# A change to a kernel

A Trainium2 kernel in raw Bass. Each change is traced through the code before it is run; then its result is given, and at the end why.

## The inputs

From the reference program:

~~~python
D_MODEL = 1024
BATCH = 1
SEQ = 256
DEPTH = 1
DEC_BATCH = 8
DEC_SEQ = 4
PAST_LEN = 1024
PAGE_SIZE = 128
MLA_HEADS = 8
MLA_NOPE = 64
MLA_ROPE = 32
MLA_V = 64
Q_LORA = 384
KV_LORA = 256
MLA_SCALE = (MLA_NOPE + MLA_ROPE) ** -0.5
DSA_HEADS = 8
DSA_KV_HEADS = 2
DSA_HEAD_DIM = 64
DSA_SCALE = DSA_HEAD_DIM ** -0.5
IDX_HEADS = 8
IDX_DIM = 64
IDX_ROPE = 32
IDX_TOPK_MAX = 256
IDX_W_SCALE = (IDX_HEADS * IDX_DIM) ** -0.5
REL_BUCKETS = 32
REL_MAX_DIST = 128
PEER_HEADS = 8
PEER_NKEYS = 128
PEER_EXPERTS = PEER_NKEYS * PEER_NKEYS
PEER_QDIM = 256
PEER_HALF = PEER_QDIM // 2
PEER_TOPK = 16
PEER_CHUNK = 256
ROPE_THETA = 10000.0
NORM_EPS = 1e-6
Q_BLOCK = 128
SPLITS = (Q_LORA, KV_LORA, MLA_ROPE, DSA_HEADS * DSA_HEAD_DIM, DSA_KV_HEADS * DSA_HEAD_DIM,
          DSA_KV_HEADS * DSA_HEAD_DIM, IDX_HEADS * IDX_DIM, IDX_DIM, IDX_HEADS)
D_IN = sum(SPLITS)
MIX_WIDTH = MLA_HEADS * MLA_V + DSA_HEADS * DSA_HEAD_DIM
kernel_name = 'hybrid_mla_dsa_peer_step'
~~~

The reference program's inputs, by name, type and shape:

~~~text
x_prompt: float32 [1, 256, 1024]
x_sample: float32 [8, 4, 1024]
cache_ckv: float32 [1, 80, 128, 256]
cache_krope: float32 [1, 80, 128, 32]
cache_k: float32 [1, 80, 128, 2, 64]
cache_v: float32 [1, 80, 128, 2, 64]
cache_kidx: float32 [1, 80, 128, 64]
page_table: int32 [8, 8]
rel_bias: float32 [32, 8]
g_attn: float32 [1, 1024]
w_in: float32 [1, 1024, 2024]
g_q: float32 [1, 384]
w_uq: float32 [1, 384, 768]
g_kv: float32 [1, 256]
w_uk: float32 [1, 256, 8, 64]
w_uv: float32 [1, 256, 8, 64]
w_out: float32 [1, 1024, 1024]
g_ffn: float32 [1, 1024]
w_pq: float32 [1, 1024, 2048]
peer_keys: float32 [1, 8, 2, 128, 128]
peer_u: float32 [1, 16384, 1024]
peer_v: float32 [1, 16384, 1024]
g_final: float32 [1024]
~~~

## The kernel

This version passes the check below. Parts that the changes do not touch are left out, as marked.

~~~python
import math
from contextlib import ExitStack
import numpy as np
import concourse.bass as bass
from concourse import mybir
F32 = mybir.dt.float32
U32 = mybir.dt.uint32
I32 = mybir.dt.int32
ALU = mybir.AluOpType
ACT = mybir.ActivationFunctionType
AX = mybir.AxisListType
DM, SEQ, NB, NT, PAST, PAGE = 1024, 256, 8, 4, 1024, 128
NPG = PAST // PAGE
NH, NOPE, ROPE, VD = 8, 64, 32, 64
# ... lines 15 to 19 left out
EPS = 1e-6
# ... lines 21 to 26 left out
P = [128, 128, NB * NT]
ROW0 = [0, 128, 256]
SPL = [QL, KVL, ROPE, NH * HD, KG * HD, KG * HD, NH * IDX, IDX, NH]
OFF = [sum(SPL[:i]) for i in range(len(SPL))]
O_CQ, O_CKV, O_KR, O_QB, O_KB, O_VB, O_QI, O_KI, O_WI = OFF
DIN = sum(SPL)
ZC = [512, 512, 512, DIN - 1536]
SK = PAST + NB * NT
UC = [(0, 512), (512, 512), (1024, NB * NT)]
# ... lines 36 to 42 stand in the diff
NRING = 6
# ... lines 44 to 50 stand in the diff
GELU_LAG, SUM_LAG, V_LAG = 3, 8, 5
W_IN, W_PQ, W_HEADS, W_PROMPT, W_INDEX, W_MID = 1, 2, 4, 5, 4, {"m": 3, "d": 2}
GB, GRP, BLK, SUB = 4, 2, 256, 4
# ... lines 54 to 56 left out
SLOTS = [128, 128, 32]
BASE = [sum(SLOTS[:t]) for t in range(3)]
FRONT = 5 * W_IN + 4 * W_HEADS + 8 * W_PQ + 16 * CHOOSE
# ... lines 60 to 65 stand in the diff
def build(nc, inp, cst, out, scr_b, scr_d, scr_s, scr_z1, scr_z2):
    ctx = ExitStack()
    with ctx:
        def sb(name, shape, dt=F32):
            return ctx.enter_context(nc.sbuf_tensor(name, shape, dt))
        def sem(name):
            return ctx.enter_context(nc.semaphore(name))
        ident = sb("ident", [128, 128])
        ropet = sb("ropet", [128, 3, 64])
        wide_c = sb("wide_consts", [128, WIDE_C])
        tri, sel32, sel64 = wide_c[:, 0:256], wide_c[:, 256:288], wide_c[:, 288:288 + WIDE]
        iota16 = wide_c[:, 352:368]
        newmask, rowsum = (wide_c[:, at:at + GRP * 32].rearrange("p (g c) -> p g c", g=GRP) for at in (368, 432))
        g_attn = sb("g_attn_sb", [128, DM])
        g_ffn = sb("g_ffn_sb", [128, DM])
        g_fin = sb("g_fin_sb", [128, DM])
# ... lines 82 to 95 stand in the diff
        eid = [sb(f"eid{t}", [128, SLOTS[t]], U32) for t in range(3)]
        gate = [sb(f"gate{t}", [128, SLOTS[t]]) for t in range(3)]
        ckv_nat = sb("ckv_nat", [128, 3, KVL])
        v_nat = sb("v_nat", [128, 3, 128])
        ckv_t = sb("ckv_t", [128, 2, 288])
        kk_t = sb("kk_t", [QKD, 288])
        kb_t = sb("kb_t", [128, 288])
        small = sb("small", [128, 128 + NB * NPG])
# ... lines 104 to 110 stand in the diff
        gelus = sb("gelus", [128, RC])
        wts = sb("wts", [128, RC])
        wflat = sb("wring", [128, NW * 8 * CW])
# ... lines 114 to 116 left out
        kr_2 = sb("kr_2", [128, BLK])
        xt_f = sb("xt", [128, 1024])
        xt = [xt_f[:, 0:8 * P[t]].rearrange("p (k n) -> p k n", k=8) for t in range(3)]
        mix_f = sb("mix_t", [128, 1024])
        xn2 = mix_f
        mix_t = [mix_f[:, 0:8 * P[t]].rearrange("p (k n) -> p k n", k=8) for t in range(3)]
        ql_f = sb("ql_t", [128, 2048])
        ql_t = ql_f[:, :].rearrange("p (c h n) -> p c h n", c=2, h=NH)
# ... lines 125 to 129 left out
        shared = sb("shared", [128, SHARED])
        used = [0]
        def carve(base, at, parts, *shape):
            n = int(np.prod(shape))
            a = base[0:parts, at:at + n]
            if len(shape) == 1:
                return a
            names = "abc"[:len(shape)]
            return a.rearrange(f"p ({' '.join(names)}) -> p {' '.join(names)}", **dict(zip(names[1:], shape[1:])))
# ... lines 139 to 160 left out
        kr_t = [xt_2[:, :], shared[:, SHARED - BLK:SHARED], kr_2[:, :]]
# ... lines 162 to 166 left out
        s_s = [region(f"s_s{i}", 128, BLK + 32) for i in range(2)]
        pt_s = [region(f"pt_s{i}", 128, BLK) for i in range(2)]
        pt_n = region("pt_n", 32, 128)
        part = [region(f"part{i}", 128, KVL) for i in range(SUB)]
        whole = region("whole", 128, KVL)
        relu_s = [carve(shared, used[0] - 256 * (5 - 2 * i), 128, 512) for i in range(2)]
        wexp = carve(xt_f, 768, 32, GRP, 128)
        wcol = small[:, 112:112 + GRP]
        ql_s = carve(ql_f, 0, 128, 2, NB, 32)
        i_s = carve(ql_f, 512, 32, SK)
        q_rope_s = carve(ql_f, 1568, 128, GRP, 128)
        qq_s = qq_t[:, 0:2, :].rearrange("p h n -> p (h n)").rearrange("p (b q) -> p b q", q=32)
        o_s = carve(xt_f, 0, 128, 2, NH, 32)
        q_idx_s = carve(xt_f, 0, 128, 4, 64)
        qblk = carve(xt_f, 512, 128, NB, 32)
        used[0] = 0
# ... lines 183 to 193 left out
        cand = ql_f[:, 0:512].rearrange("p (h c) -> p h c", h=2)
        hot = ql_f[:, 512:1024].rearrange("p (s c) -> p s c", c=16)
        lodge = [rows_f[:, 0:4096], rows_f[:, 4096:8192], rows_f[:, 8192:12288], wflat[:, :]]
        LODGED = [[("in", 0), ("out", 0), ("pq", 1)], [("in", 1), ("out", 1), ("pq", 2)], [("in", 2), ("pq", 3)], [("in", 3)]]
        first_pq = [f[:, :].rearrange("p (k c) -> p k c", k=8) for f in (zflat, ql_f)]
# ... lines 199 to 204 stand in the diff
        x_in_sb = [x[0], x[1], shared[0:32, DM:2 * DM]]
        xt_in = [xt[0], rows_f[:, 12288:13312].rearrange("p (k n) -> p k n", k=8), xt_2[:, :].rearrange("p (k n) -> p k n", k=8)]
        hot_u = ql_f[0:32, 0:GU]
        relb = small[0:32, 120:128]
        bias_row = bias_df[0:NH, 0:GU]
        acc = ctx.enter_context(nc.psum_tensor("acc", [128, DM], F32))
        banks = [ctx.enter_context(nc.psum_tensor(f"bank{i}", [128, 512], F32)) for i in range(NRING)]
        bank_full = [sem(f"bank{i}_full") for i in range(NRING)]
        bank_free = [sem(f"bank{i}_free") for i in range(NRING)]
# ... lines 214 to 219 left out
        def full(ins, name):
            ins.then_inc(bank_full[turn[name] % NRING], 1)
        def ready(eng, name):
            n = turn[name]
            eng.wait_ge(bank_full[n % NRING], n // NRING + 1)
            return banks[n % NRING]
# ... lines 226 to 230 left out
        class Signal:
            def __init__(self, name, steps, unit=1):
                self.sem, self.unit, self.sent = sem(name), unit, 0
                self.at = {k: i + 1 for i, k in enumerate(steps)}
            def send(self, ins, step):
                self.sent += 1
                assert self.at[step] == self.sent, (self.at, step)
                ins.then_inc(self.sem, self.unit)
            def wait(self, eng, step):
                eng.wait_ge(self.sem, self.at[step] * self.unit)
        tiles = [0, 1, 2]
        first_in = sem("first_consts_in")
        consts_in = sem("consts_in")
        hot_in, post_in, keys_in = sem("hot_in"), sem("post_consts_in"), sem("keys_in")
        lodge_in = [sem(f"lodge{i}_in") for i in range(4)]
        first_pq_in = sem("first_pq_in")
        z1_out, z2_out, z_in = sem("z1_stored"), sem("z2_stored"), sem("z_loaded")
        small_w_in = sem("small_w_in")
        x_in = [sem(f"x{t}_in") for t in tiles]
        y_out = sem("y_stored")
        w_in_slot = [sem(f"w_slot{i}_in") for i in range(4)]
# ... lines 252 to 255 left out
        page_ids_in = sem("page_ids_in")
        idx_in = [sem(f"index_pages{b}_in") for b in range(2)]
        lat_in = [sem(f"latent_pages{i}_in") for i in range(3)]
        kv_in = [sem(f"kv_pages{i}_in") for i in range(3)]
        scr_d_out, scr_s_out, bias_in = sem("scratch_d_out"), sem("scratch_s_out"), sem("bias_in")
        bias_row_out = sem("bias_row_stored")
        stored_z = sem("stored_z")
# ... lines 263 to 265 left out
        qrope_ready = Signal("qrope_ready", tiles)
        HG = [NH * P[1] * (t + 1) // 512 for t in (0, 1)]
        probs_ready = Signal("probs_ready", [(k, t, g) for t in (0, 1) for k in "md" for g in range(HG[t])])
        STEPS_S = [(k, e) for k in "md" for e in range(STEPS)]
        GROUPS_S = [(k, g) for k in "md" for g in range(GRP)]
        logits_sb = Signal("logits_sb", list(probs_ready.at) + STEPS_S)
        exps_ready = Signal("exps_ready", list(probs_ready.at) + STEPS_S)
        shift_ready = Signal("block_shifts_ready", GROUPS_S)
        factor_ready = Signal("block_factors_ready", GROUPS_S)
        whole_ready = Signal("whole_ready", GROUPS_S)
        queries_ready = sem("sample_queries_ready")
        relu_used = Signal("relu_used", [(t, g) for t in (0, 1) for g in range(HG[t])])
        wexp_ready = Signal("wexp_ready", [0])
        sel_ready = Signal("sel_ready", tiles)
        w_even_used = Signal("w_even_used", [c for c in CHUNKS if c[2] % 2 == 0])
# ... lines 281 to 287 stand in the diff
        slots_ready = sem("slots_ready")
        chain_v, chain_a = sem("vector_chain"), sem("scalar_chain")
        links = {"v": 0, "a": 0}
        def link(eng, ins):
            k, s = {id(nc.vector): ("v", chain_v), id(nc.scalar): ("a", chain_a)}[id(eng)]
            links[k] += 1
            ins.then_inc(s, 1)
            eng.wait_ge(s, links[k])
# ... lines 296 to 298 left out
        def chunk_count(n):
            return 16 * sum(place(m) == place(n) for m in range(n + 1))
# ... lines 301 to 303 left out
            return f.rearrange("p (h k c) -> p h k c", h=2, k=8)
        def lodged(eng, w, c):
# ... lines 306 to 316 stand in the diff
            def __init__(self, name, slot, lag):
                self.slot, self.lag, self.done, self.n = slot, lag, 0, 0
# ... lines 319 to 324 left out
            def advance(self, w):
                self.weight += w
                self.log.append((self.t, w))
# ... lines 328 to 339 left out
        V = nc.vector
        A = nc.scalar
        def mm(o, l, r, start=True, stop=True):
            return T.matmul(o, lhsT=l, rhs=r, start=start, stop=stop, skip_group_check=True)
# ... lines 344 to 346 left out
        def _(pe):
# ... lines 348 to 353 left out
            def z_product(t, c):
                w, b = lodged(pe, "in", c), take(pe, ("z", c, t))
                for k in range(8):
                    i = mm(b[0:P[t], 0:ZC[c]], xt_in[t][:, k, :], w[:, k, 0:ZC[c]], k == 0, k == 7)
                full(i, ("z", c, t))
            def z_product_of_sample(c):
# ... lines 360 to 364 left out
                full(i, ("z2", c))
            def sum_slot(t, n):
                if n % PAIR < PAIR - 1:
                    return
# ... lines 369 to 375 stand in the diff
                for j in range(PAIR):
                    v = u * PAIR + j
                    pe.wait_ge(v_in[v % RV], (v // RV + 1) * 16)
                for c in range(2):
                    for j in range(PAIR):
                        g, m = (WIDE * j, WIDE) if t < 2 else (0, 32)
                        i = mm(acc[g:g + m, c * 512:c * 512 + 512], spread[u % RD][:, j, 0:m],
                               v_ring[(u * PAIR + j) % RV][:, c * 512:c * 512 + 512], False, False)
                i.then_inc(sums_done, 1)
            experts = Experts("PE", sum_slot, SUM_LAG)
            share = experts.share
            def transpose_x(t, what):
                for c in range(2):
                    b = take(pe, (what, t, c))
                    src = xn_in[t] if what == "x" else xn2
# ... lines 391 to 394 left out
            def chunk_wait(key):
# ... lines 396 to 398 left out
            def heads_part(t):
                n, r0 = P[t], ROW0[t]
                cq_ready.wait(pe, t)
# ... lines 402 to 405 left out
                post_ready.wait(pe, t)
# ... lines 407 to 423 left out
                qrope_ready.wait(pe, t)
# ... lines 425 to 453 left out
            def prompt(t):
# ... lines 455 to 466 left out
                def logits(kind, g):
                    if kind == "d" and g == 0:
                        sel_ready.wait(pe, t)
# ... lines 470 to 481 left out
                def probs(n, kind, g):
                    probs_ready.wait(pe, (kind, t, g))
# ... lines 484 to 527 left out
            def sample():
                r0 = ROW0[2]
                new = slice(r0, r0 + 32)
                def group(a, g):
                    return a[:, GB * g:GB * g + GB, :].rearrange("p b q -> p (b q)")
                def index_logits(b):
                    pe.wait_ge(idx_in[b], 16 * 4 * NB)
# ... lines 535 to 557 left out
                def logits(kind, e):
                    g, last = e // SUB, e % SUB == SUB - 1
                    c0 = e % SUB * BLK
# ... lines 561 to 563 left out
                    n, o = k[:, BLK:BLK + 32], k[:, 0:BLK]
                    if kind == "m":
                        if last:
                            mm(n, ident[:, :], newmask[:, g, :], True, False)
                            for c in range(2):
                                mm(n, group(ql_s[:, c, :, :], g), ckv_t[:, c, new], False, False)
                            mm(n, group(qq_s[IDX:QKD, :, :], g), kk_t[IDX:QKD, new], False, True)
                        mm(o, q_rope_s[:, g, :], kr_t[e % 3], True, False)
                        for c in range(2):
                            for q in range(GB):
                                i = mm(k[32 * q:32 * q + 32, 0:BLK], ql_s[:, c, GB * g + q, :], ckp_t[:, q, c, :], False, c == 1)
                    else:
                        if last:
                            mm(n, group(rep, g), i_s[:, PAST:SK], True, False)
                            mm(n, fan[:, :], bias_s[:, PAST:SK], False, False)
                            mm(n, group(qblk, g), kb_t[:, new], False, True)
                        mm(o, group(rep, g), i_s[:, c0:c0 + BLK], True, False)
                        mm(o, fan[:, :], bias_s[:, c0:c0 + BLK], False, False)
                        for q in range(GB):
                            i = mm(k[32 * q:32 * q + 32, 0:BLK].rearrange("p (a b) -> p a b", a=2), qblk[:, GB * g + q, :],
                                   kd_t[e % 3][:, q, :, :], False, True)
                    full(i, (kind + "s", e))
                def turn(kind, e):
                    exps_ready.wait(pe, (kind, e))
# ... lines 588 to 590 left out
                    if e % SUB == SUB - 1:
                        i = tr(k[0:32, BLK:BLK + 128], s_s[e % 2][:, BLK:BLK + 32])
                    full(i, (kind + "spt", e))
                def attend(kind, e):
                    last = e % SUB == SUB - 1
# ... lines 596 to 605 left out
                def fold(kind, g):
                    whole_ready.wait(pe, (kind, g))
# ... lines 608 to 611 left out
                wexp_ready.wait(pe, 0)
# ... lines 613 to 634 left out
                for kind in "md":
                    if kind == "d":
                        sel_ready.wait(pe, 2)
# ... lines 638 to 656 left out
            def wo_product(c, t):
# ... lines 658 to 662 left out
                else:
                    for half in range(2):
                        key = (t, "out", 2 * c + half)
                        w = chunk_wait(key)
# ... lines 667 to 686 left out
            def query_product(c, t):
                n = P[t]
                b = take(pe, ("pq", c, t))
                for q in range(4):
                    w = lodged(pe, "pq", c)[:, q // 2, :, :] if t == 0 else chunk_wait((t, "pq", 2 * c + q // 2))
# ... lines 692 to 709 left out
            xn_ready.wait(pe, 0)
            transpose_x(0, "x")
            read_done(pe, ("x", 0, 1))
            for c in range(4):
# ... lines 714 to 716 left out
                if c in (1, 2):
                    xn_ready.wait(pe, c)
# ... lines 719 to 722 left out
            for t in tiles:
# ... lines 724 to 738 left out
                xn2_ready.wait(pe, t)
# ... lines 740 to 760 left out
        def _(act):
# ... lines 762 to 774 left out
            def keep_z2(c):
                b, last = ready(act, ("z2", c)), ZC[c] - 384
                copy(None, z2_kept[c][0:96, :], b[0:96, 0:128], False)
                copy(("z2", c), z2_kept[c][96:128, 0:last], b[96:128, 0:last])
            def gelu_slot(t, n):
# ... lines 780 to 783 left out
                act.wait_ge(dots_done, n + 1)
                link(A, A.activation(gelus[:, k:k + PAIR], dots[:, k:k + PAIR], ACT.Gelu))
                for i in range(PAIR):
                    g = A.activation(wts[:, k + i:k + i + 1], gelus[:, k + i:k + i + 1], ACT.Copy,
                                     scale=gate[t][:, n - BASE[t] - PAIR + 1 + i:n - BASE[t] - PAIR + 2 + i])
                link(A, g)
                if u >= RD:
                    act.wait_ge(sums_done, u - RD + 1)
                m, sel = (WIDE, sel64) if t < 2 else (32, sel32)
                for i in range(PAIR):
                    g = A.activation(spread[u % RD][:, i, 0:m], sel[:, 0:m], ACT.Copy, scale=wts[:, k + i:k + i + 1])
                g.then_inc(spread_done, 1)
            experts = Experts("Activation", gelu_slot, GELU_LAG)
            share = experts.share
            def root(step, cols=slice(4, 5)):
# ... lines 799 to 804 stand in the diff
                o = xt_in[t] if what == "x" else xt[t]
                for c in range(2):
                    b = ready(act, (what, t, c))
                    copy((what, t, c), o[:, 4 * c:4 * c + 4, :], split(b[:, 0:4 * P[t]], 4, P[t]))
            def heads_part(t):
                n, r0 = P[t], ROW0[t]
# ... lines 811 to 814 left out
                copy(None, kk_t[:, r0:r0 + n], b[0:QKD, 256:256 + n], False)
                copy(("kv", t), kb_t[:, r0:r0 + n], b[:, 384:384 + n])
# ... lines 817 to 823 stand in the diff
                    heads = b[0:n, 0:384].rearrange("p (h d) -> p h d", d=QKD)
                    copy(None, q_nope[0:n, c * 256:(c + 1) * 256].rearrange("p (h d) -> p h d", d=NOPE),
# ... lines 826 to 831 left out
                for c in range(2):
# ... lines 833 to 835 left out
                    else:
                        for rows_, scale in ((slice(0, IDX), 1.0), (slice(IDX, QKD), MLA_SCALE)):
                            copy(("qq", t, c), free(qq_s[rows_, 0, 16 * c:16 * c + 1], (NT, 4), (32, NB), (1, NT)),
# ... lines 839 to 851 left out
            def prompt(t):
# ... lines 853 to 855 left out
                for g in range(HG[t]):
                    b = ready(act, ("idx", t, g))
                    if g >= 2:
                        relu_used.wait(act, (t, g - 2))
                    drained(A.activation(relu[g % 2][:, :], b[:, :], ACT.Relu), ("idx", t, g))
                    share(1)
                act.wait_ge(stored_z, 80 * (t + 1))
                def exps(n, kind, g):
                    logits_sb.wait(act, (kind, t, g))
                    for j in range(hp):
                        s = s_b[n % 2][:, j * nk:(j + 1) * nk]
                        i = A.activation(s, s, ACT.Exp, bias=small[:, 32 + 8 * (n % 2) + j:33 + 8 * (n % 2) + j],
                                         accum_out=small[:, 48 + 8 * (n % 2) + j:49 + 8 * (n % 2) + j])
# ... lines 869 to 902 left out
            def sample():
# ... lines 904 to 911 left out
                def exps(kind, e):
                    w = BLK + 32 * (e % SUB == SUB - 1)
                    logits_sb.wait(act, (kind, e))
# ... lines 915 to 919 left out
                    i = A.activation(s_s[e % 2][:, 0:w], k[:, 0:w], ACT.Exp, bias=small[:, 32 + e:33 + e],
                                     accum_out=small[:, 48 + e:49 + e])
                    exps_ready.send(i, (kind, e))
                    exps_ready.wait(act, (kind, e))
                    drained(A.activation(small[:, 40:41], small[:, 48 + e:49 + e], ACT.Copy), (kind + "s", e))
                def factors(kind, g):
                    shift_ready.wait(act, (kind, g))
                    w = small[:, 64 + SUB * g:64 + SUB * g + SUB]
                    factor_ready.send(A.activation(w, w, ACT.Exp), (kind, g))
                def outputs(kind, e):
                    k = ready(act, (kind + "spt", e))
                    last = e % SUB == SUB - 1
# ... lines 932 to 972 left out
            def gate_exps(t, p):
# ... lines 974 to 976 left out
                A.activation(g, g, ACT.Exp).then_inc(gate_exp, 1)
# ... lines 978 to 993 left out
            for t in tiles:
# ... lines 995 to 1005 left out
                root(("h", t))
# ... lines 1007 to 1010 left out
                if t:
                    share(W_IN)
                    for c in range(4):
# ... lines 1014 to 1018 left out
                        gate_exps(t, c)
                        share(CHOOSE)
# ... lines 1021 to 1027 stand in the diff
                        copy(("pq", part, 0), qp_t[0][:, 2 * h:2 * h + 2, :], split(b[:, 0:256], 2, 128))
                    gate_exps(t, 0)
                    queries(1, t)
# ... lines 1031 to 1033 left out
                    for c in range(4):
# ... lines 1035 to 1037 left out
                        experts.advance(CHOOSE)
                        experts.advance(CHOOSE)
                        gate_exps(t, c + 1)
# ... lines 1041 to 1053 stand in the diff
                    dve.wait_ge(dots_done, BASE[t])
                m = WIDE if t < 2 else 32
                for j in range(PAIR if t < 2 else 1):
                    for q in range(128 // m):
                        i = V.tensor_copy(xr[m * q:m * q + m, j, :], xn2[m * j:m * j + m, :])
# ... lines 1059 to 1061 left out
            def mean_square(src, width, col, junk):
                n = src.shape[0]
                a = small[0:n, col:col + 1]
                link(V, V.tensor_tensor_reduce(out=junk, in0=src, in1=src, scale=1.0, scalar=0.0, op0=ALU.mult,
                                               op1=ALU.add, accum_out=a))
                return V.tensor_scalar(a, a, 1.0 / width, EPS, ALU.mult, ALU.add)
            def norm(src, gain, o, col):
                a = small[0:src.shape[0], col:col + 1]
                return V.scalar_tensor_tensor(out=o, in0=src, scalar=a, in1=gain, op0=ALU.mult, op1=ALU.mult)
            def rms(src, gain, o, step, sig, t):
                square_ready.send(mean_square(src, DM, 4, o), step)
                root_ready.wait(dve, step)
                a = small[0:src.shape[0], 4:5]
                link(V, V.reciprocal(a, a))
                if sig is xn_ready and t == 0:
                    dve.wait_ge(first_in, FIRST_IN)
                sig.send(norm(src, gain, o, 4), t)
                sig.wait(dve, t)
            def rope(t, src, heads, stride, o, o_stride):
                n = P[t]
                cc = free(ropet[0:n, t, 0:1], (0, heads), (1, 32))
                for half in range(2):
                    other = src.offset + 16 * (1 - half)
                    V.tensor_tensor(rope_b[0:n, 0:heads, 16 * half:16 * half + 16],
                                    bass.AP(src.tensor, other, [list(src.ap[0]), [stride, heads], [1, 16]]),
                                    free(ropet[0:n, t, 32 + 16 * half:33 + 16 * half], (0, heads), (1, 16)), ALU.mult)
                link(V, V.tensor_tensor(rope_a[0:n, 0:heads, :], free(src, (stride, heads), (1, 32)), cc, ALU.mult))
                return V.tensor_tensor(free(o, (o_stride, heads), (1, 32)), rope_a[0:n, 0:heads, :],
# ... lines 1090 to 1101 stand in the diff
                    dve.wait_ge(post_in, POST_IN)
                    read_done(dve, ("z", 3, t))
                else:
# ... lines 1105 to 1110 left out
                square_ready.send(mean_square(z_kv, KVL, 1, ckv_nat[0:n, t, :]), ("z", t))
                root_ready.wait(dve, ("z", t))
                link(V, V.reciprocal(small[0:n, 0:2], small[0:n, 0:2]))
                cq_ready.send(norm(z_q, g_q[0:n, :], cqn[0:n, :], 0), t)
                norm(z_kv, g_kv[0:n, :], ckv_nat[0:n, t, :], 1)
# ... lines 1116 to 1133 left out
            def normalise(key, s, width, heads, c):
                exps_ready.wait(dve, key)
# ... lines 1136 to 1143 left out
            def prompt(t):
# ... lines 1145 to 1148 left out
                for g in range(HG[t]):
                    read_done(dve, ("idx", t, g))
                    for j in range(hp):
                        h = g * hp + j
                        i = V.scalar_tensor_tensor(out=iscore[:, 0:nk], in0=relu[g % 2][:, j * nk:(j + 1) * nk],
                                                   scalar=small[:, 16 + h:17 + h], in1=first, op0=ALU.mult, op1=ALU.add)
# ... lines 1155 to 1157 left out
                        else:
                            relu_used.send(i, (t, g))
                            relu_used.wait(dve, (t, g))
                    share(1)
                def best(r):
                    src = iwork[:, 0:nk] if r else iscore[:, 0:nk]
                    link(V, V.max(small[:, 24:32], src))
                    link(V, V.match_replace(out=iwork[:, 0:nk], in_to_replace=small[:, 24:32], in_values=src,
                                            imm_value=TAKEN))
                def selected():
                    link(V, V.tensor_scalar(iscore[:, 0:nk], iwork[:, 0:nk], TAKEN, -NEG, ALU.is_equal, ALU.mult))
# ... lines 1169 to 1177 stand in the diff
                    if n >= 2:
                        k2, g2 = steps[n - 2]
                        ready(dve, (k2 + "pt", t, g2))
                    s = s_b[n % 2]
                    add = free(mask, (0, hp), (1, nk)) if kind == "m" else bias_d[:, g * hp:(g + 1) * hp, 256 - nk:256]
# ... lines 1183 to 1187 left out
                    logits_sb.send(V.tensor_reduce(out=small[:, 32 + c:32 + c + hp],
                                                   in_=s.rearrange("p (a b) -> p a b", a=hp), axis=AX.X, op=ALU.max,
                                                   negate=True), (kind, t, g))
                for n in range(2 * HG[t] + 1):
# ... lines 1192 to 1199 left out
                            selected()
                    if n:
                        kind, g = steps[n - 1]
# ... lines 1203 to 1208 stand in the diff
                V.memset(q_idx_s[:, :, :], 0.0)
                V.memset(q_rope_s[:, :, :], 0.0)
                link(V, V.memset(qblk[:, :, :], 0.0))
                for g2 in range(KG):
                    q = slice(g2 * 64, g2 * 64 + 64)
                    V.tensor_scalar(free(qblk[q, 0, g2 * 16:g2 * 16 + 1], (32, NB), (NT, HR), (1, NT)),
                                    free(qb_t[q, 0, 0:1], (NT, NB), (128, HR), (1, NT)), DSA_SCALE, None, ALU.mult)
# ... lines 1216 to 1224 left out
                    drained(V.tensor_scalar(relu_s[g], k[:, :], 0.0, wcol[:, g:g + 1], ALU.max, ALU.mult), ("is", b, g))
                def scores(b):
                    k = ready(dve, ("ir", b))
                    drained(V.tensor_copy(i_s[:, b * 512:b * 512 + 512], k[0:32, :]), ("ir", b))
# ... lines 1229 to 1237 left out
                def shifts(kind, g):
                    at = SUB * g
                    m = small[:, 32 + at:32 + at + SUB]
                    logits_sb.wait(dve, (kind, at + SUB - 1))
# ... lines 1242 to 1244 left out
                def unite(kind, g):
                    at, w = SUB * g, KVL if kind == "m" else 128
                    f, m = small[:, 64 + at:64 + at + SUB], small[:, 76:76 + SUB]
                    exps_ready.wait(dve, (kind, at + SUB - 1))
                    factor_ready.wait(dve, (kind, g))
# ... lines 1250 to 1263 left out
                    whole_ready.wait(dve, (kind, g))
# ... lines 1265 to 1278 left out
                drained(V.tensor_tensor(i_s[:, PAST:SK], k[0:32, 0:32], newmask_i[:, :], ALU.add), ("ir", "new"))
                read_done(dve, ("ir", "new"))
                share(W_INDEX)
                def rounds():
                    for r in range(TOPK_S // 8 // STEPS):
                        link(V, V.max(small[0:32, 24:32], i_s))
                        link(V, V.match_replace(out=i_s, in_to_replace=small[0:32, 24:32], in_values=i_s, imm_value=TAKEN))
                for kind in "md":
                    greatest(kind, 0)
                    for e in range(STEPS):
# ... lines 1289 to 1295 left out
                        keep(kind, e)
                        if e % SUB == SUB - 1:
                            shifts(kind, e // SUB)
                        share(W_MID[kind])
                    if kind == "m":
                        link(V, V.tensor_scalar(i_s, i_s, TAKEN, -NEG, ALU.is_equal, ALU.mult))
                        sel_ready.send(V.tensor_scalar(i_s, i_s, NEG, None, ALU.add), 2)
                    unite(kind, 1)
            def top16(score, work, values, index, last=None):
                m = len(score)
# ... lines 1306 to 1311 left out
                if last:
                    drained(i, last)
                    read_done(dve, last)
# ... lines 1315 to 1326 left out
            def choose(t, p, pause):
# ... lines 1328 to 1350 left out
                spread_slots(t, p, eid[t], eu).then_inc(slots_ready, 1)
# ... lines 1352 to 1418 left out
            for t in (1, 2):
                assert sum(w for u, w in handovers["DVE"] if u == t) == SHARES[t], (t, sum(w for u, w in handovers["DVE"] if u == t))
        @block.gpsimd
        def _(pool):
            read_done(pool, ("bias", 2))
            nc.gpsimd.dma_start(scr_b, bias_row).then_inc(bias_row_out, 16)
            pool.wait_ge(bias_row_out, 16)
# ... lines 1426 to 1443 stand in the diff
                    out=v_ring[n % RV], out_offset=None, in_=inp["peer_v"],
                    in_offset=bass.IndirectOffsetOnAxis(ap=eid[t][:, n - BASE[t]:n - BASE[t] + 1], axis=0)
                ).then_inc(v_in[n % RV], 16)
            for t in tiles:
                for j in range(SLOTS[t]):
# ... lines 1449 to 1461 stand in the diff
                fetch_v(n)
        @block.sync
        def _(sp):
            def load(o, i, s):
                sp.dma_start(o, i).then_inc(s, 16)
            def bcast(src, n):
                return bass.AP(src.tensor, src.offset, [[0, 128], [1, n]])
            sp.dma_start(x[0][:, :], inp["x_prompt"][0, 0:128, :]).then_inc(x_in[0], 16)
            load(ident[:, :], cst["ident"], first_in)
            load(g_attn[:, :], bcast(inp["g_attn"], DM), first_in)
            post_consts = [(ropet[:, :, :], cst["rope"]), (g_q[:, :], bcast(inp["g_q"], QL)), (g_kv[:, :], bcast(inp["g_kv"], KVL)),
                           (uk_t[:, :, :], inp["w_uk"]), (w_uq[:, :, :], inp["w_uq"])]
            assert 16 * len(post_consts) == POST_IN
            consts = [(wide_c[:, :], cst["wide"]), (short_c[:, :], cst["short"]), (g_ffn[:, :], bcast(inp["g_ffn"], DM)),
# ... lines 1476 to 1487 left out
            def chunk_used(n):
                t, w, c = CHUNKS[n]
                if c % 2 == 0:
                    w_even_used.wait(sp, CHUNKS[n])
# ... lines 1492 to 1503 left out
            def store_rows(t):
                n, zt = P[t], zs[t]
                post_ready.wait(sp, t)
# ... lines 1507 to 1510 left out
            def page(table, pg, o, arrived):
                sp.dma_start(o, table[bass.ds(pg, 1), :, :].rearrange("a p c -> p (a c)")).then_inc(arrived, 16)
# ... lines 1513 to 1536 left out
            def output(t):
                y_ready.wait(sp, t)
                o = out["y_p"][t * 128:(t + 1) * 128, :] if t < 2 else out["y_s"]
                sp.dma_start(o, xn2[0:P[t], :]).then_inc(y_out, 16)
# ... lines 1541 to 1578 left out
            lodge_columns("pq", 3)
# ... lines 1580 to 1586 left out
            chunks(1, "out", 2, 4)
            sp.wait_ge(page_ids_in, 16)
            chunks(1, "pq", 0, 3, PRELOADED)
# ... lines 1590 to 1595 stand in the diff
            ready(sp, ("pq", 3, 1))
# ... lines 1597 to 1602 stand in the diff
                ready(sp, ("is", e - 1, 1) if e < 3 else ("mso", 0))
                step_pages("m", e)
            for e in range(SUB, STEPS):
                ids = step_ids(e)
# ... lines 1607 to 1624 left out
def shape_constants():
# ... lines 1626 to 1637 left out
    ht = np.arange(32) % NT
    s = np.arange(NB)
    rep = (b[:, None, None] == s[None, :, None]) & (t[:, None, None] == ht[None, None, :])
    q = np.arange(128)
    qb, qt, gr = q // 32, q % NT, np.arange(GRP)
    newmask = np.where((b[None, None, :] == GB * gr[None, :, None] + qb[:, None, None])
                       & (t[None, None, :] <= qt[:, None, None]), 0, NEG)
    rowsum = (b[None, None, :] == GB * gr[None, :, None] + qb[:, None, None]) & (t[None, None, :] == qt[:, None, None])
    fan = np.arange(32)[:, None] == q[None, :] % 32
    newmask_i = np.where((b[None, :] == b[:, None]) & (t[None, :] <= t[:, None]), 0, NEG)
    sel = np.concatenate([(np.arange(128)[:, None] % m) == np.arange(m)[None, :] for m in (32, WIDE)], 1)
    rope = np.zeros((3 * 128, 64), f)
    rope[0:288] = np.concatenate([cos, cos, -sin, sin], 1)
    tri = np.where(col <= np.arange(128)[:, None], 0, NEG)
# ... lines 1652 to 1659 stand in the diff
def laid_out(inputs):
    a = {k: np.asarray(v) for k, v in inputs.items()}
    def columns(w):
        return w.reshape(8, 128, -1, CW).transpose(2, 1, 0, 3).reshape(-1, 128, 8 * CW)
    w_in = a["w_in"][0].reshape(8, 128, DIN)
    a["w_in"] = np.concatenate([w_in[:, :, 512 * c:512 * c + n].transpose(1, 0, 2).reshape(128, -1) for c, n in enumerate(ZC)], 1)
    half = NH * VD
    mixed = a["w_out"][0, half:].reshape(KG, HR, HD, DM).transpose(1, 0, 2, 3).reshape(half, DM)
    a["w_out"] = columns(np.concatenate([a["w_out"][0, 0:half], mixed], 0))
    a["w_pq"] = columns(a["w_pq"][0])
    a["w_uk"] = a["w_uk"][0].reshape(KVL, HR, 128).transpose(2, 1, 0)
    a["w_uq"] = a["w_uq"][0].reshape(3, 128, -1).transpose(1, 0, 2)
    a["w_uv"] = a["w_uv"][0].reshape(2, 128, -1).transpose(1, 0, 2)
    a["peer_keys"] = a["peer_keys"][0].transpose(3, 0, 1, 2).reshape(128, 2 * NH, KEYS)
# ... lines 1674 to 1689 left out
def kernel(**inputs):
# ... lines 1691 to 1693 left out
    arrays, inp, cst, out = {}, {}, {}, {}
    laid = laid_out(inputs)
    for name in INPUTS:
        a = np.ascontiguousarray(laid[name])
        arrays[f"in_{name}"] = a
        inp[name] = nc.dram_tensor(f"in_{name}", a.shape, mybir.dt.from_np(a.dtype), kind="ExternalInput").ap()
    inp["peer_u"], inp["peer_v"] = (inp[n].rearrange("l e d -> (l e) d") for n in ("peer_u", "peer_v"))
    for name, a in shape_constants().items():
        arrays[f"const_{name}"] = a
        cst[name] = nc.dram_tensor(f"const_{name}", a.shape, F32, kind="ExternalInput").ap()
# ... lines 1704 to 1707 left out
    scr_s = nc.dram_tensor("bias_rows_sample", (32, WS), F32, kind="Internal").ap()
# ... lines 1709 to 1713 left out
~~~

## The check

Each version is built for the chip and then run in the instruction-level simulator with its race detector on. The run must end, and the outputs must be finite and agree with the reference within bounds. A version can fail by a data race, a semaphore race, a deadlock, NaN or inf, wrong values, a read of memory that it has not written, or a refusal by the build. The simulator fills memory that was never written with NaN and refuses most reads of bytes that still belong to an earlier tile.

## Change 1, to the kernel above

~~~diff
--- before.py
+++ after.py
@@ -36,7 +36,7 @@
 NEG = -1e30
 TAKEN = -3e38
 GU = 1156
-WIDE_C, SHORT_C = 496, 161 + 32 * 8
+WIDE_C, SHORT_C = 625, 33 + 32 * 8
 WD = 383
 WS = 1031
 FIRST_IN, HOT_IN, POST_IN, CONSTS_IN = 16 * 2, 16 * 2, 16 * 5, 16 * 5
@@ -44,7 +44,7 @@
 SHARED = 4800
 NW = 2
 CW = 256
-RU, RV, RD = 6, 8, 4
+RU, RV, RD = 7, 8, 4
 PAIR = 2
 WIDE = 128 // PAIR
 RC = 8 * PAIR
@@ -60,6 +60,14 @@
 SHARES = [16 * CHOOSE, FRONT + 12 + 9 * W_PROMPT, FRONT + 3 * W_INDEX + 2 * STEPS * sum(W_MID.values())]
 PARTS = [[(0, 1), (1, 1), (2, 2), (4, 2), (6, 2)]] + [[(2 * c, 2) for c in range(4)]] * 2
 CHOSEN = [sum(len(p) for p in PARTS[:t]) for t in range(3)]
+U_GUESTS = [(24, 118), (144, sum(SLOTS) - 1)]
+U_PLACE, U_LAST, U_USE = [], [], []
+for n in range(sum(SLOTS)):
+    places = [*range(RU), *(RU + i for i, (a, b) in enumerate(U_GUESTS) if a <= n <= b)]
+    last = {p: max([m for m in range(n) if U_PLACE[m] == p], default=-1) for p in places}
+    U_PLACE.append(min(places, key=lambda p: (last[p], p)))
+    U_LAST.append(last[U_PLACE[n]])
+    U_USE.append(U_PLACE[:n].count(U_PLACE[n]))
 FIRST_SLOT = [0, EARLY, 128, 256]
 def free(ap, *dims):
     return bass.AP(ap.tensor, ap.offset, [list(ap.ap[0])] + [list(d) for d in dims])
@@ -82,14 +90,15 @@
         g_q = sb("g_q_sb", [128, QL])
         g_kv = sb("g_kv_sb", [128, KVL])
         short_c = sb("short_consts", [32, SHORT_C])
-        newmask_i, fan, ones = short_c[:, 0:32], short_c[:, 32:160], short_c[:, 160:161]
-        rep = short_c[:, 161:161 + NB * 32].rearrange("p (b c) -> p b c", b=NB)
+        newmask_i, ones = short_c[:, 0:32], short_c[:, 32:33]
+        fan, eps = wide_c[32:64, 496:624], wide_c[:, 624:625]
+        rep = short_c[:, 33:33 + NB * 32].rearrange("p (b c) -> p b c", b=NB)
         w_uq = sb("w_uq_sb", [128, 3, NH * QKD])
         uk_t = sb("uk_t", [128, HR, KVL])
         w_uv = sb("w_uv_sb", [128, 2, NH * VD])
         keys_t = sb("keys_t", [128, 16, KEYS])
         bias_d = sb("bias_d", [128, NH, 256])
-        bias_s = sb("bias_s", [32, SK])
+        more_u = sb("more_u", [128, DM])
         x_b = [sb(f"x{i}", [128, DM]) for i in range(2)]
         x = [x_b[t % 2] for t in range(3)]
         xr = sb("xr", [128, PAIR, DM])
@@ -104,7 +113,7 @@
         page_sb = small[0:1, 128:128 + NB * NPG].bitcast(I32)
         rows = sb("rows", [128, 13, DM])
         rows_f = rows[:, :, :].rearrange("p a b -> p (a b)")
-        u_ring = [g_attn[:, :]] + [rows[:, i, :] for i in range(5)]
+        u_ring = [g_attn[:, :], more_u[:, :]] + [rows[:, i, :] for i in range(5)] + [b[:, :] for b in x_b]
         v_ring = [rows[:, i, :] for i in (5, 6, 7, 12, 8, 9, 10, 11)]
         spread = [sb(f"spread{i}", [128, PAIR, WIDE]) for i in range(RD)]
         dots = sb("dots", [128, RC])
@@ -199,6 +208,7 @@
         xr_f = xr[:, :, :].rearrange("p a b -> p (a b)")
         bias_df = bias_d[:, :, :].rearrange("p h k -> p (h k)")
         zs = [z, z, bias_df[0:32, 0:DIN]]
+        bias_s = bias_df[32:64, 0:SK]
         z1_kept = xr_f[:, 0:1024]
         z2_kept = [f[:, :, :].rearrange("p a b -> p (a b)") for f in spread]
         xn_in = [z[:, 0:DM], shared[:, 0:DM], shared[0:32, 2 * DM:3 * DM]]
@@ -281,7 +291,7 @@
         xn2_ready = Signal("xn2_ready", tiles)
         ROOTS = [("x", 0), ("x", 1), ("x", 2), ("z", 0), ("h", 0), ("z", 1), ("h", 1), ("z", 2), ("y", 0), ("h", 2), ("y", 1),
                  ("y", 2)]
-        square_ready = Signal("mean_square_ready", ROOTS)
+        square_ready = Signal("mean_square_ready", [r for r in ROOTS if r[0] != "y"])
         root_ready = Signal("root_ready", ROOTS)
         gate_sub = sem("gate_sub")
         gate_exp = sem("gate_exp")
@@ -306,11 +316,11 @@
             i = [k for k in range(4) if (w, c) in LODGED[k]][0]
             eng.wait_ge(lodge_in[i], 16 * (LODGED[i].index((w, c)) + 1))
             return lodge_view(lodge[i], w, c)
-        u_in = [sem(f"u{i}_in") for i in range(RU)]
+        u_in = [sem(f"u{i}_in") for i in range(RU + 2)]
         v_in = [sem(f"v{i}_in") for i in range(RV)]
         dots_done = sem("dots_done")
         spread_done, sums_done = sem("spread_weights_of_quads_done"), sem("sums_of_quads_done")
-        acc_read = sem("acc_read")
+        bias_s_in = sem("sample_bias_in")
         y_ready = Signal("y_ready", tiles)
         handovers = {}
         class Experts:
@@ -369,7 +379,7 @@
                 m, u = P[t], n // PAIR
                 if u == BASE[t] // PAIR:
                     if t:
-                        pe.wait_ge(acc_read, t)
+                        y_ready.wait(pe, t - 1)
                     for c in range(2):
                         mm(acc[0:m, c * 512:(c + 1) * 512], ident[0:m, 0:m], x[t][0:m, c * 512:(c + 1) * 512], True, False)
                 pe.wait_ge(spread_done, u + 1)
@@ -799,6 +809,15 @@
                 s = small[0:P[step[1]], cols]
                 square_ready.wait(act, step)
                 root_ready.send(A.activation(s, s, ACT.Sqrt), step)
+            def y_root(t):
+                n = P[t]
+                a = small[0:n, 12:13]
+                act.wait_ge(sums_done, (BASE[t] + SLOTS[t]) // PAIR)
+                if t:
+                    y_ready.wait(act, t - 1)
+                junk = shared[0:n, 2560:2560 + DM] if t else xn2[0:n, :]
+                link(A, A.activation(junk, acc[0:n, :], ACT.Square, accum_out=a))
+                root_ready.send(A.activation(a, a, ACT.Sqrt, bias=eps[0:n, :], scale=1.0 / DM), ("y", t))
             def split(a, m, n):
                 return a.rearrange("p (a b) -> p a b", a=m)[:, :, 0:n]
             def x_evac(what, t):
@@ -817,7 +836,7 @@
                 b = ready(act, ("qb", t))
                 copy(("qb", t), qb_t[:, :, 0:n], split(b[:, 0:4 * n], 4, n))
                 if t == 2:
-                    root(("y", 0))
+                    y_root(0)
                 share(W_HEADS)
                 for c in range(2):
                     b = ready(act, ("q", t, c))
@@ -1021,7 +1040,7 @@
                         share(CHOOSE)
                     experts.rest(t - 1)
                     if t == 2:
-                        root(("y", 1))
+                        y_root(1)
                 else:
                     for h, part in enumerate("ab"):
                         b = ready(act, ("pq", part, 0))
@@ -1041,13 +1060,14 @@
                         experts.advance(CHOOSE)
                         experts.advance(CHOOSE)
             experts.rest(2)
-            root(("y", 2))
+            y_root(2)
         @block.vector
         def _(dve):
             def dot_slot(t, n):
                 k, j = n % RC, n % PAIR if t < 2 else 0
-                dve.wait_ge(u_in[n % RU], (n // RU + 1) * 16)
-                V.tensor_tensor_reduce(out=u_ring[n % RU], in0=u_ring[n % RU], in1=xr[:, j, :], scale=1.0, scalar=0.0,
+                u = u_ring[U_PLACE[n]]
+                dve.wait_ge(u_in[U_PLACE[n]], (U_USE[n] + 1) * 16)
+                V.tensor_tensor_reduce(out=u, in0=u, in1=xr[:, j, :], scale=1.0, scalar=0.0,
                                        op0=ALU.mult, op1=ALU.add, accum_out=dots[:, k:k + 1]).then_inc(dots_done, 1)
             def replicate(t):
                 if t:
@@ -1090,12 +1110,13 @@
                                        rope_b[0:n, 0:heads, :], ALU.add)
             def finish(t):
                 n = P[t]
-                dve.wait_ge(sums_done, (BASE[t] + SLOTS[t]) // PAIR)
-                V.tensor_copy(x[t][0:n, :], acc[0:n, :]).then_inc(acc_read, 1)
-                dve.wait_ge(acc_read, t + 1)
+                root_ready.wait(dve, ("y", t))
+                a = small[0:n, 12:13]
+                link(V, V.reciprocal(a, a))
                 if t == 2:
                     dve.wait_ge(y_out, 32)
-                rms(x[t][0:n, :], g_fin[0:n, :], xn2[0:n, :], ("y", t), y_ready, t)
+                y_ready.send(norm(acc[0:n, :], g_fin[0:n, :], xn2[0:n, :], 12), t)
+                y_ready.wait(dve, t)
             def post(t):
                 n, zt = P[t], zs[t]
                 if t == 0:
@@ -1169,9 +1190,7 @@
                     sel_ready.send(V.scalar_tensor_tensor(out=iscore[:, 0:nk], in0=iscore[:, 0:nk], scalar=NEG, in1=mask,
                                                           op0=ALU.add, op1=ALU.add), t)
                     if t == 0:
-                        dve.wait_ge(bias_in, 16 * (NH + 1))
-                        V.tensor_copy(free(bias_s[:, PAST + NT:PAST + NT + 1], (NT, NB - 1), (1, NT)),
-                                      free(bias_s[:, PAST:PAST + 1], (0, NB - 1), (1, NT)))
+                        dve.wait_ge(bias_in, 16)
                 steps = [(k, g) for k in "md" for g in range(HG[t])]
                 def logits(n, kind, g):
                     b = ready(dve, (kind, t, g))
@@ -1203,6 +1222,9 @@
                         normalise((kind, t, g), s_b[(n - 1) % 2], nk, hp, 8 * ((n - 1) % 2))
                     share(W_PROMPT)
             def sample():
+                dve.wait_ge(bias_s_in, 16 * NH)
+                V.tensor_copy(free(bias_s[:, PAST + NT:PAST + NT + 1], (NT, NB - 1), (1, NT)),
+                              free(bias_s[:, PAST:PAST + 1], (0, NB - 1), (1, NT)))
                 wexp_ready.send(V.tensor_tensor(free(wexp[:, 0, 0:1], (32, NB), (NT, NH), (1, NT)),
                                                 free(small[0:32, 16:17], (0, NB), (1, NH), (0, NT)),
                                                 free(rep[:, 0, 0:1], (32, NB), (NT, NH), (1, NT)), ALU.mult), 0)
@@ -1426,18 +1448,13 @@
             nc.gpsimd.dma_start(scr_s.rearrange("(h t) c -> h t c", h=NH), bass.AP(scr_b.tensor, 0, [[GU, NH], [0, NT], [1, WS]])
                                 ).then_inc(scr_s_out, 16)
             nc.gpsimd.dma_start(scr_d, bass.AP(scr_b.tensor, GU - 384, [[0, 128], [GU, NH], [1, WD]])).then_inc(scr_d_out, 16)
-            pool.wait_ge(scr_s_out, 16)
-            for h in range(NH):
-                nc.gpsimd.dma_start(bias_s[h * NT:(h + 1) * NT, 0:PAST + NT],
-                                    bass.AP(scr_s.tensor, h * NT * WS + NT - 1, [[WS - 1, NT], [1, PAST + NT]])
-                                    ).then_inc(bias_in, 16)
             pool.wait_ge(scr_d_out, 16)
             nc.gpsimd.dma_start(bias_d[:, :, :], bass.AP(scr_d.tensor, 127, [[NH * WD - 1, 128], [WD, NH], [1, 256]])
                                 ).then_inc(bias_in, 16)
             def fetch_v(n):
                 t = [k for k in tiles if n >= BASE[k]][-1]
-                if n in (3, 4):
-                    ready(pool, ("z", 3, 1) if n == 3 else ("pq", 3, 0))
+                if n in (0, 3, 4):
+                    ready(pool, {0: ("pq", 2, 0), 3: ("z", 3, 1), 4: ("pq", 3, 0)}[n])
                 if n >= RV:
                     pool.wait_ge(sums_done, (n - RV) // PAIR + 1)
                 nc.gpsimd.indirect_dma_start(
@@ -1449,13 +1466,17 @@
                     n = BASE[t] + j
                     if j in [h * SLOTS[t] // 8 for h, _ in PARTS[t]]:
                         pool.wait_ge(slots_ready, CHOSEN[t] + [h * SLOTS[t] // 8 for h, _ in PARTS[t]].index(j) + 1)
-                    if n in (1, 5):
-                        ready(pool, ("pq", 1 + n // 4, 0))
-                    if n >= RU:
-                        pool.wait_ge(dots_done, n - RU + 1)
+                    if n == 2:
+                        ready(pool, ("pq", 1, 0))
+                    if n == U_GUESTS[0][0]:
+                        pool.wait_ge(sums_done, 1)
+                    if n == U_GUESTS[1][0]:
+                        pool.wait_ge(sums_done, BASE[1] // PAIR + 1)
+                    if U_LAST[n] >= 0:
+                        pool.wait_ge(dots_done, U_LAST[n] + 1)
                     nc.gpsimd.indirect_dma_start(
-                        out=u_ring[n % RU], out_offset=None, in_=inp["peer_u"],
-                        in_offset=bass.IndirectOffsetOnAxis(ap=eid[t][:, j:j + 1], axis=0)).then_inc(u_in[n % RU], 16)
+                        out=u_ring[U_PLACE[n]], out_offset=None, in_=inp["peer_u"],
+                        in_offset=bass.IndirectOffsetOnAxis(ap=eid[t][:, j:j + 1], axis=0)).then_inc(u_in[U_PLACE[n]], 16)
                     if n >= V_LAG:
                         fetch_v(n - V_LAG)
             for n in range(BASE[2] + SLOTS[2] - V_LAG, BASE[2] + SLOTS[2]):
@@ -1590,6 +1611,10 @@
             logits_sb.wait(sp, ("d", 1, HG[1] - 1))
             sp.wait_ge(z2_out, 16 * 16)
             sp.dma_start(zs[2], scr_z2).then_inc(z_in, 16)
+            sp.wait_ge(scr_s_out, 16)
+            for h in range(NH):
+                sp.dma_start(bias_s[h * NT:(h + 1) * NT, 0:PAST + NT],
+                             bass.AP(scr_s.tensor, h * NT * WS + NT - 1, [[WS - 1, NT], [1, PAST + NT]])).then_inc(bias_s_in, 16)
             chunks(1, "pq", 3, 8, PRELOADED)
             ready(sp, ("pq", 2, 1))
             index_pages(0)
@@ -1597,6 +1622,7 @@
             index_pages(1)
             step_pages("m", 0)
             output(0)
+            sp.wait_ge(dots_done, U_GUESTS[0][1] + 1)
             load(x[2][0:P[2], :], inp["x_sample"].rearrange("b t d -> (b t) d"), x_in[2])
             store_rows(2)
             for e in range(1, SUB):
@@ -1652,8 +1678,9 @@
     c = {
         "ident": np.eye(128),
         "rope": rope.reshape(3, 128, 64).transpose(1, 0, 2),
-        "wide": np.concatenate([tri, sel, np.tile(np.arange(16), (128, 1)), newmask.reshape(128, -1), rowsum.reshape(128, -1)], 1),
-        "short": np.concatenate([newmask_i, fan, np.ones((32, 1)), rep.reshape(32, -1)], 1),
+        "wide": np.concatenate([tri, sel, np.tile(np.arange(16), (128, 1)), newmask.reshape(128, -1), rowsum.reshape(128, -1),
+                                np.concatenate([np.zeros((32, 128)), fan, np.zeros((64, 128))], 0), np.full((128, 1), EPS)], 1),
+        "short": np.concatenate([newmask_i, np.ones((32, 1)), rep.reshape(32, -1)], 1),
         "hot": np.arange(REL_B)[:, None] == bucket[None, :],
     }
     return {k: np.ascontiguousarray(v, dtype=f) for k, v in c.items()}
~~~

### Trace

1. Hunks in order.
- Constants: `WIDE_C` 625, `SHORT_C` 289; `RU` 7.
- New tables `U_GUESTS`, `U_PLACE`, `U_LAST`, `U_USE`.
- `fan` moves to `wide_c[32:64, 496:624]`; `eps` is `wide_c[:, 624:625]`; `ones`, `rep` shift.
- Tensor `bias_s` is replaced by `more_u`; `u_ring` gains `more_u`, `x_b[0]`, `x_b[1]`.
- `bias_s` becomes `bias_df[32:64, 0:SK]`.
- `square_ready` loses the "y" steps; `u_in` has 9 semaphores; `acc_read` goes, `bias_s_in` comes.
- PE seeds `acc` after `y_ready(t-1)`.
- ACT `y_root`: Square of `acc` into `junk`, Sqrt on `small[:, 12]`; three call sites.
- DVE `dot_slot` uses the tables; `finish` reads `acc` directly; the `bias_s` copy moves to `sample`.
- Pool: `bias_s` loads removed; new guards on `fetch_v` and the u fetch.
- SP: `bias_s` loads added; a `dots_done` wait before loading `x[2]`.
- Host constants rearranged.

2. Do the constants add up? Wide: 496 + 128 + 1 = 625. Short: 32 + 1 + 256 = 289 = 33 + 256. `fan` sits in rows 32..63 of the host array, matching the slice. `eps` is filled in all 128 rows. Both match the tensor shapes.

3. Operand partitions. `mm(o, fan[:, :], bias_s[:, c0:c0 + BLK])`: both operands start at partition 32, a legal row position, with K = 32. It shares a bank with matmuls whose operands start at partition 0: `mm(o, group(rep, g), i_s[...], True, False)` just before it. Is this two row tiles writing one bank? The Trainium skill, PSUM — Partial Sum Buffer, states that two TensorE writes from different row tiles of one tiling mode into one bank and quadrant raise a collision, and that software must synchronise them. The sequence in kind "d":
- `mm(o, group(rep, g), i_s[:, c0:c0+BLK], True, False)`: K = 32, partitions 0..31, row tile 0, output `k[:, 0:256]`, all 128 partitions.
- `mm(o, fan, bias_s[:, c0:c0+BLK], False, False)`: K = 32, partitions 32..63, row tile 32, same output bytes.
No wait or semaphore stands between them. Before the change both were row tile 0. Now two 32-row tiles write the same bank, the same quadrants and the same 256 columns back to back. This starts at e = 0 of kind "d" and repeats on every step, and on `n` when `last`. The same page gives an error from four fp32 columns per matmul upward; these have 256 and 32. The conflict is in the instruction stream on every schedule. Whether the build refuses it or the race detector names it, the Trainium skill does not say. Finding: a PSUM bank conflict.

4. `bias_s` over `bias_d`. The last prompt reader is DVE's `add = bias_d[...]` in `logits`. SP issues the loads after `logits_sb.wait(sp, ("d", 1, HG[1] - 1))`, which is sent by the reduce of the last such step. `zs[2]` takes partitions 0..31 and `bias_s` takes 32..63, so the two DMAs are disjoint. `scr_s` is read after `sp.wait_ge(scr_s_out, 16)`. `bias_in` now has one DMA, and the wait is 16. `bias_s_in` gets 8 × 16 = 128, waited in full. The DVE copy into `bias_s[:, 1028:1056]` precedes `sel_ready.send(..., 2)`, which PE waits on before kind "d". These waits close the step.

5. The ring tables by hand. For n = 0..6 the places are 0..6, then round robin. At n = 24, place 7 (`x_b[0]`) has last = -1 and is chosen. It is used up to n = 118 at most. Place 8 (`x_b[1]`) is used from n = 144 to 287. `U_LAST[n]` is the previous user of the place, and `pool.wait_ge(dots_done, U_LAST[n] + 1)` covers its in-place reduce. Each place holds one DMA in flight, so `(U_USE[n] + 1) * 16` can be met by that DMA only.

6. Guest `x_b[0]`. The last reader of `x[0]` is now the seed `mm(acc, ident, x[0])` at u = 0, since `finish` no longer writes or reads `x`. `sums_done >= 1` comes from a later matmul of that call, and matmuls complete in order. Pool waits on it at n = 24. Can that deadlock? Sum u = 0 needs v slots 0 and 1, fetched at n = 5 and 6, and dots 0 and 1; all are earlier. The `x[2]` load follows `dots_done >= 119`, and dots 0..118 cover every guest use. Guest `x_b[1]`: the seed is at u = 64, and `sums_done >= 65` is waited at n = 144; v slots 128 and 129 are fetched at n = 133 and 134. Both guests are ordered by these lines.

7. Guards on `rows`. Previously n = 1 wrote `rows[0]` after ("pq", 1, 0), and n = 5 wrote `rows[4]` after ("pq", 2, 0). Now n = 2 writes `rows[0]` after ("pq", 1, 0). `rows[4]`, the start of `lodge[1]`, is written at n = 6. `fetch_v(0)` runs at n = 5 and waits ("pq", 2, 0) before writing `rows[5]`, so n = 6 follows that wait. `more_u` at n = 1 is first written by its own DMA.

8. `acc` between engines. ACT reads it after `sums_done` reaches 64, 128, 144. DVE reads it after `root_ready("y", t)`. PE reseeds after `y_ready(t-1)`, which is sent by DVE's read. The three engines are chained, so no two meet on those banks. The activation reads both banks, 1024 columns, as fp32. `norm` has one PSUM tensor input and an SBUF pointer scalar, which is legal.

9. `small[:, 12]`. ACT writes it, `link` orders Square before Sqrt, DVE inverts it after `root_ready`, and the next `y_root` waits `y_ready(t-1)`. Other users of column 12 would be in lines left out. The value is sqrt(sum/1024 + eps), as before.

10. The `junk` target. For t = 0 ACT writes `xn2` (`mix_f`) inside `heads_part(2)`. Earlier readers are PE's `wo_product`, `transpose_x` and DVE's `replicate(0)`; the latter precedes the dots that `sums_done >= 64` implies. When `mix_t[1]` and tile 1's `xn2` are last read relative to this point is in lines left out. `replicate(1)` waits `dots_done >= 128` and then reads `xn2`; whether it reads before ACT's write depends on where its signal is waited, which is also left out. For t ≥ 1, `shared[:, 2560:3584]` overlaps regions whose offsets are left out. Neither can be decided from the printed lines.

11. Signals. `square_ready` keeps the order of the nine remaining steps; `root_ready` keeps all twelve, and `y_root` stands where `root(("y", t))` stood. SBUF shrinks by 128 bytes for `bias_s` against `more_u` and by 512 for `short_c`, and grows by 516 for `wide_c`.

12. Weighing. The guest buffers, `acc` and the `bias_s` loads are closed by printed waits. The `junk` writes are undecided, and would also be data races if open. The one fault that the printed lines show on every schedule is step 3: moving `fan` and `bias_s` to partitions 32..63 puts two row tiles into one PSUM bank with nothing between them. The forecast is a failure reported as a PSUM bank conflict, with a build refusal or an undetected pass as the lesser outcomes.

Verdict before the run: it fails with a data race (chance of passing: 35 in 100).

### Result

The version failed with a data race.

~~~text
PsumBankConflict: PSUM bank conflict (core 0): PE WRITE(bank1) and the earlier PE WRITE(bank1) both use PSUM bank 3, partitions 0-31, and nothing orders them: the earlier instruction is PE instruction #1631 and engine PE is only synchronized with PE instructions through #1626. PSUM collision: two Tensor Engine matmuls from different row tiles (stationary operands at SBUF partitions 0 and 32, tiling mode 32x128) write the same PSUM bank quadrant (partitions 0-127 and 0-127) without ordering. The PE array runs different row tiles of one tiling mode concurrently; on trn2 this is NRT error 1004 (PSUM_COLLISION) at 4 or more fp32 columns per matmul and silently wrong sums at 1-2 columns.
Prior Instruction I-2314 :  PE Matmult wait:S[bank1_free]>=33 out=[dt.float32@bank1_set:[[512, 128], [1, 256]]] in=[dt.float32@ql_t_set+512:[[2048, 32], [1, 256]], dt.float32@short_consts_set+33:[[289, 32], [1, 128]]] start_tensor_calc=True stop_tensor_calc=False tile_size=(32, 128) tile_position=(0, 0) 
Current Instruction I-2315 :  PE Matmult out=[dt.float32@bank1_set:[[512, 128], [1, 256]]] in=[dt.float32@bias_d_set+65536:[[2048, 32], [1, 256]], dt.float32@wide_consts_set+20496:[[625, 32], [1, 128]]] start_tensor_calc=False stop_tensor_calc=False tile_size=(32, 128) tile_position=(32, 0) 
~~~

## Trying a fix

Step 3 found this fault. I-2314 is the `rep` product at `tile_position=(0, 0)`, I-2315 the `fan` product at `(32, 0)`, both writing `bank1`. The repair removes the second row tile. `fan`'s host columns are zero outside rows 32 to 63, so a 128-row contraction gives the same sum, also for `n`.

~~~diff
--- before.py
+++ after.py
@@ -92,5 +92,5 @@
         short_c = sb("short_consts", [32, SHORT_C])
         newmask_i, ones = short_c[:, 0:32], short_c[:, 32:33]
-        fan, eps = wide_c[32:64, 496:624], wide_c[:, 624:625]
+        fan, eps = wide_c[:, 496:624], wide_c[:, 624:625]
         rep = short_c[:, 33:33 + NB * 32].rearrange("p (b c) -> p b c", b=NB)
         w_uq = sb("w_uq_sb", [128, 3, NH * QKD])
@@ -586,8 +586,8 @@
                         if last:
                             mm(n, group(rep, g), i_s[:, PAST:SK], True, False)
-                            mm(n, fan[:, :], bias_s[:, PAST:SK], False, False)
+                            mm(n, fan[:, :], bias_df[:, PAST:SK], False, False)
                             mm(n, group(qblk, g), kb_t[:, new], False, True)
                         mm(o, group(rep, g), i_s[:, c0:c0 + BLK], True, False)
-                        mm(o, fan[:, :], bias_s[:, c0:c0 + BLK], False, False)
+                        mm(o, fan[:, :], bias_df[:, c0:c0 + BLK], False, False)
                         for q in range(GB):
                             i = mm(k[32 * q:32 * q + 32, 0:BLK].rearrange("p (a b) -> p a b", a=2), qblk[:, GB * g + q, :],
~~~

Both `fan` products now span all 128 rows, like the `qblk` products that already follow in the same bank, so no 32-row tile starts at partition 32. The added rows of `bias_df` hold `zs[2]` and old bias values, which are finite and multiplied by zero. New risk: a left-out write to those rows that is not ordered against PE, or a non-finite value there. The `junk` writes of `y_root(1)` and `y_root(2)` may also hide a second fault. A pass is more likely than not. Chance of passing: 76 in 100.

The patched version passed the check.

The run confirms that the patched version passes the whole check; it was not run on a chip. The patch cures the fault: both `fan` products contract 128 rows from partition 0, and no wait is added. It gives up the narrow read: PE also reads `zs[2]` and old bias rows, which must stay finite and ordered against writes. Semaphore waits between the `rep` and `fan` products, also between the `fan` product on `n` and the `rep` product on `o`, would be another repair; this was not run. The `n` edit was not tested alone.

## Why change 1 failed

The rule: different row tiles of one tiling mode may run concurrently, so queue order does not keep their writes to one bank quadrant apart. It stands in the message and in the Trainium skill, PSUM — Partial Sum Buffer. In the kernel before the change, both operand pairs started at partition 0 and formed one row tile, which protected these lines. By that page a chip would report error 1004 at this width (not run on a chip).

The trace in hindsight. The forecast was right: the deciding step, step 3, holds.

The result settles its open doubt: the build accepts the pair and the race detector reports it. Step 10 rested on left-out lines and named no fault; the patched version leaves the `junk` line untouched and passed, so the check finds no fault in it, though the order that protects it is not printed. Step 9 (other users of column 12) also leaned on left-out lines, as did step 7 (what the ("pq", c, 0) waits guard); the same pass bears on both.

To carry over. When a change moves a matmul operand of fewer than 128 partitions to another start partition, check the neighbouring matmuls that write the same PSUM bank: two row tiles of one tiling mode writing one bank quadrant need, for example, a wait or an explicit drain between them, separate banks or quadrants, a common start partition, a merge into one matmul, or a contraction widened with zero rows so that it no longer forms a second row tile.
